# A change to a kernel

A Trainium2 kernel in Tile. Each change is traced through the code before it is run; then its result is given, and at the end why.

## The inputs

From the reference program:

~~~python
D_MODEL = 1024
BATCH = 1
SEQ = 512
DEPTH = 2
A_HEADS = 8
HEAD_DIM = 64
A_WIDTH = A_HEADS * HEAD_DIM
IDX_HEADS = 4
IDX_DIM = 64
TOPK_MAX = 256
Q_BLOCK = 128
ATTN_SCALE = HEAD_DIM ** -0.5
IDX_SCALE = (IDX_DIM ** -0.5) * (IDX_HEADS ** -0.5)
ROPE_THETA = 500000.0
ROT_DIM = HEAD_DIM // 4
B_HEADS = 4
B_DK = 32
B_DV = 64
B_KWIDTH = B_HEADS * B_DK
B_VWIDTH = B_HEADS * B_DV
GATE_RANK = 16
GATE_TAU = 16.0
CHUNK = 64
POOL_WINDOWS = (2, 4, 8, 16)
C_GROUPS = 4
C_GROUP_DIM = 64
C_WIDTH = C_GROUPS * C_GROUP_DIM
MIX_WIDTH = A_WIDTH + B_VWIDTH + C_WIDTH
SPLIT_SIZES = (
    A_WIDTH, A_WIDTH, A_WIDTH,
    IDX_HEADS * IDX_DIM, IDX_DIM, IDX_HEADS,
    B_KWIDTH, B_KWIDTH, B_VWIDTH, B_VWIDTH,
    GATE_RANK,
    C_WIDTH,
)
IN_WIDTH = sum(SPLIT_SIZES)
D_FF = 2816
CONV_WIDTH = 3
EPS = 1e-6
DEPTH_2 = 4
CTX_LEN = 256
GRID_W = 64
N_MIXERS = 3
N_SGU_LAYERS = (DEPTH_2 + 2) // 3
N_RWKV_LAYERS = (DEPTH_2 + 1) // 3
N_MLA_LAYERS = DEPTH_2 // 3
RMS_EPS = 1e-6
def setup_inputs(seed=0):
    out = dict(first_inputs(seed))
    for name, value in second_inputs(seed + 1).items():
        if name != "x":
            out[name + "_2"] = value
    return out
def setup_inputs(seed=0):
    import zlib
    import numpy as np
    out = dict(_drawn_inputs(seed))
    spreads = {}
    factors = {'b_gate': 8.0,
     'gla_norm_g': 5.362,
     'conv_b': 6.097,
     'ctx_2': 4.584,
     'c_ctx_2': 2.786,
     'sgu_gain_2': 8.0,
     'sgu_b_s_2': 8.0,
     'rwkv_w_lora1_2': 4.668,
     'rwkv_w_lora2_2': 4.92,
     'rwkv_a0_2': 8.0,
     'rwkv_k_k_2': 8.0,
     'rwkv_k_a_2': 8.0,
     'rwkv_ln_gain_2': 8.0,
     'rwkv_ln_bias_2': 8.0,
     'mla_q_norm_2': 8.0,
     'mla_kv_norm_2': 8.0,
     'mla_w_uq_2': 3.765,
     'mla_qk_gain_q_2': 8.0,
     'mla_qk_gain_k_2': 8.0}
    for name, (base, spread) in spreads.items():
        noise = np.random.default_rng([zlib.crc32(name.encode()), seed]).standard_normal(out[name].shape)
        drawn = base * np.exp(spread * noise) if base else spread * noise
        out[name] = __import__('jax').numpy.asarray(drawn.astype(out[name].dtype))
    for name, factor in factors.items():
        out[name] = (out[name] * factor).astype(out[name].dtype)
    return out
~~~

## The kernel

This version passes the check below. Parts that the changes do not touch are left out, as marked.

~~~python
# ... lines 1 to 5 stand in the diff
from concourse import mybir
from concourse.masks import make_identity
F32 = mybir.dt.float32
F32R = mybir.dt.float32r
I32 = mybir.dt.int32
U8 = mybir.dt.uint8
AF = mybir.ActivationFunctionType
ALU = mybir.AluOpType
AX = mybir.AxisListType
PSUM = bass.MemoryType.PSUM
D = 1024
KD = D // 128
S = 512
NCH = S // 128
C = 256
NEG = -1.0e30
class Net:
    def __init__(self, ctx, tc, ins):
        self.tc, self.nc, self.I = tc, tc.nc, ins
        nc = self.nc
        self.cp = ctx.enter_context(tc.tile_pool(name="cp", bufs=1))
# ... lines 27 to 29 left out
        self.ident = cp.tile([128, 128], F32, name="ident")
        make_identity(nc, self.ident)
# ... lines 32 to 43 left out
    def padded(self, pool, name, n):
        pads = [pool.tile([128, n + 8], F32, name=f"{name}{k}", bufs=1) for k in range(KD)]
# ... lines 46 to 49 left out
    def residual_tiles(self, pool, ctx_pool=None):
        if pool is not None:
            self.xpad, self.xT = self.padded(pool, "xT", S)
        if ctx_pool is not None:
            self.cpad, self.cT = self.padded(ctx_pool, "cT", C)
    @contextmanager
    def psum(self, na, nb, nw=0, nn=0):
        with ExitStack() as st:
            pool = lambda n, b: st.enter_context(self.tc.tile_pool(name=n, bufs=b, space=PSUM)) if b else None
            self.pa, self.pb, self.pw, self.pn = pool("pa", na), pool("pb", nb), pool("pw", nw), pool("pn", nn)
            yield
    def acc(self, shape=None):
        return self.pa.tile([128, 512], F32, tag="acc", name="acc")
    def wide(self):
        return self.pw.tile([128, 1024], F32, tag="wide", name="wide")
    def narrow(self):
        return self.pn.tile([128, 1024], F32, tag="narrow", name="narrow")
    def aux(self):
        return self.pb.tile([128, 512], F32, tag="aux", name="aux")
    def columns(self, name, parts, pool=None):
# ... lines 70 to 72 left out
        st = self.sp.tile([128, 128], F32, tag="colstage", name="colstage", bufs=1)
        at, where = 0, {}
        for key, cnt, ap in parts:
            nc.sync.dma_start(st[at:at + cnt, :], ap)
            where[key] = (at, cnt)
            at += cnt
        ps = self.aux()
        nc.tensor.transpose(ps[:, :n], st[:n, :], self.ident[:n, :n])
# ... lines 81 to 83 left out
    def wtile(self, srcs, kt, cols):
# ... lines 85 to 91 left out
        nc.scalar.copy(hi, raw)
# ... lines 93 to 105 left out
    def mm3(self, outs, w, h, first, last):
        mm = self.nc.tensor.matmul
        for n, (a, b) in enumerate(((w[0], h[0]), (w[0], h[1]), (w[1], h[0]))):
            for out, t0, t1 in outs:
                mm(out, lhsT=a, rhs=b[:, t0:t1], start=first and n == 0, stop=last and n == 2)
    def strip(self, outs, w, h, c0=0, m=128, first=True, last=True):
        for k, (hi, lo) in enumerate(w):
            self.mm3([(o[:m], t0, t1) for o, t0, t1 in outs], (hi[:, c0:c0 + m], lo[:, c0:c0 + m]), h[k],
                     first and k == 0, last and k == len(w) - 1)
# ... lines 115 to 118 left out
    def split(self, hi, lo, src, lo_eng=None):
        nc = self.nc
        nc.scalar.copy(hi, src)
        (lo_eng or nc.vector).tensor_tensor(lo, src, hi.bitcast(F32), ALU.subtract)
    def rsqrt(self, out, y, tmp_pool, w):
# ... lines 124 to 130 left out
        for _ in range(3):
# ... lines 132 to 135 left out
    def token_rs(self, tiles, width, pool, eps, nt, want_bc=True, tag=""):
# ... lines 137 to 139 left out
        for j, x in enumerate(tiles):
# ... lines 141 to 146 left out
        ps = self.aux()
# ... lines 148 to 157 left out
    def bcast_rows(self, rs, nt, pool, tag=""):
        nc = self.nc
        dg = pool.tile([128, nt, 128], F32, tag="t", name="rs_diag")
        nc.vector.tensor_tensor(dg, self.ident[:, None, :].to_broadcast([128, nt, 128]),
                                rs[:, :, None].to_broadcast([128, nt, 128]), ALU.mult)
        ps = self.aux()
# ... lines 164 to 167 left out
def load_tokens(net, src, nt, dst, pool):
    nc = net.nc
    st = []
    for c in range(nt):
        t = pool.tile([128, D], F32, tag=f"xst{c}", name="xst", bufs=1)
        nc.sync.dma_start(t, src[c * 128:(c + 1) * 128, :])
        st.append(t)
    for k in range(KD):
        ps = net.aux()
        for c in range(nt):
            nc.tensor.transpose(ps[:, c * 128:(c + 1) * 128], st[c][:, k * 128:(k + 1) * 128], net.ident)
        if k % 2:
            nc.scalar.copy(dst[k], ps[:, :nt * 128])
        else:
            nc.vector.tensor_copy(dst[k], ps[:, :nt * 128])
def store_tokens(net, src, nt, dst, pool):
    nc = net.nc
    for c in range(nt):
        o = pool.tile([128, D], F32, tag="ost", name="ost", bufs=2)
        for half in range(2):
            ps = net.aux()
            for j in range(4):
                k = half * 4 + j
                nc.tensor.transpose(ps[:, j * 128:(j + 1) * 128], src[k][:, c * 128:(c + 1) * 128], net.ident)
            if half:
                nc.scalar.copy(o[:, half * 512:half * 512 + 512], ps)
            else:
                nc.vector.tensor_copy(o[:, half * 512:half * 512 + 512], ps)
        nc.sync.dma_start(dst[c * 128:(c + 1) * 128, :], o)
# ... lines 197 to 200 left out
ROPE_THETA = 500000.0
# ... lines 202 to 211 left out
def rope_tables(net, cp):
    nc = net.nc
    inv = (np.float32(ROPE_THETA) ** (-(np.arange(0, 16, 2, dtype=np.float32)) / np.float32(16))).astype(np.float32)
# ... lines 215 to 219 left out
    for i in range(8):
        nc.vector.tensor_scalar(r[:, :, i:i + 1], pf[:, :, None], float(inv[i]), None, ALU.mult)
# ... lines 222 to 246 left out
class Block1:
    def __init__(self, net, cp):
        self.net, self.cp = net, cp
# ... lines 250 to 256 left out
        net, nc, cp = self.net, self.net.nc, self.cp
# ... lines 258 to 300 left out
        net, nc = self.net, self.net.nc
# ... lines 302 to 309 left out
    def layer(self, l, side=None):
        net, tc = self.net, self.net.tc
# ... lines 312 to 317 left out
    def attention(self, l, P, hp, ap):
        net, nc, I = self.net, self.net.nc, self.net.I
# ... lines 320 to 325 left out
        ps = net.acc()
# ... lines 327 to 329 left out
        ps = net.aux()
# ... lines 331 to 338 left out
        ps = net.aux()
# ... lines 340 to 366 left out
        def select():
            for i in range(1, NCH):
                L = (i + 1) * 128
                work = ap.tile([128, L], F32, name=f"work{i}", bufs=1)
                for h in range(IDX_H):
                    p0 = 64 * (h % 2)
# ... lines 373 to 422 left out
        def pooled_group():
            for j in range(2):
# ... lines 425 to 431 left out
                steps = ((1,), (1, 2)) if j == 0 else ((1, 2, 4), (1, 2, 4, 8))
# ... lines 433 to 449 left out
        def pooled_out():
            wpl = ap.tile([128, 2, 128], F32, name="wpl", bufs=1)
            nc.gpsimd.memset(wpl, 0.0)
            for g in range(4):
                p0 = 64 * (g % 2)
# ... lines 455 to 460 left out
                nc.vector.scalar_tensor_tensor(b, ps, P["ps"][:, j:j + 1], a.bitcast(F32), ALU.mult, ALU.subtract)
# ... lines 462 to 484 left out
    def softmax_attention(self, ap, qT, kT, v, bias, mix_tile):
        net, nc = self.net, self.net.nc
        units = [(pr, i, e) for pr in range(4) for i in range(NCH) for e in range(2)]
        def scores(pr, i, e):
            L = (i + 1) * 128
            p0 = 64 * e
# ... lines 491 to 502 left out
        def turned(s, sm, pr, i, e):
# ... lines 504 to 508 left out
            pt = net.acc()
# ... lines 510 to 515 left out
        def values(pT, pr, i, e):
            if (i, e) == (0, 0):
                po[pr] = net.aux()
            h = pr * 2 + e
            p0 = 64 * e
            for j in range(i + 1):
                nc.tensor.matmul(po[pr][p0:p0 + 64, i * 128:i * 128 + 128], lhsT=v[:, j, h * 64:h * 64 + 64],
                                 rhs=pT[:, j * 128:j * 128 + 128], start=(j == 0), stop=(j == i))
            if (i, e) == (NCH - 1, 1):
                a, b = mix_tile(pr)
                net.split(a, b, po[pr])
# ... lines 527 to 538 left out
    def gla(self, l, P, ap, tmp, idxT, qb, kb, vb, rb, mix_tile):
        net, nc, I = self.net, self.net.nc, self.net.I
# ... lines 541 to 544 left out
        ps = net.aux()
        nc.tensor.matmul(ps, lhsT=wg[64:80, :], rhs=idxT[64:80, :], start=True, stop=True)
# ... lines 547 to 557 left out
        A = [ap.tile([128, NCH, 128], F32, tag=f"gA{h}", name=f"gA{h}", bufs=1) for h in range(4)]
# ... lines 559 to 601 left out
        ps = net.aux()
# ... lines 603 to 606 left out
        st = None
        o = ap.tile([128, NCH, 256], F32, name="go", bufs=1)
        for c in range(NCH):
# ... lines 610 to 616 left out
            if c < NCH - 1:
                pu = net.aux()
                nc.tensor.matmul(pu[:, :256], lhsT=kdt[:, c * 128:c * 128 + 128], rhs=vb[:, c, :], start=True, stop=True)
                sn = ap.tile([128, 256], F32, tag="gst", name="gst", bufs=2)
# ... lines 621 to 646 left out
        net, nc, I = self.net, self.net.nc, self.net.I
# ... lines 648 to 683 left out
        for _ in side:
            pass
    def final_norm(self):
        net, nc = self.net, self.net.nc
        P = net.columns("fin", [("g", 8, net.I["final_norm_g"].rearrange("(r c) -> r c", c=128))])
        with net.tc.tile_pool(name="fin", bufs=3) as fp:
# ... lines 690 to 695 left out
class Block2:
    def __init__(self, net, cp, dram):
        self.net, self.cp, self.dram = net, cp, dram
# ... lines 699 to 718 left out
    def ada(self, i, pool):
        net, nc = self.net, self.net.nc
        W = net.I["ada_w_2"][i]
        m = self.mod[i] = self.cp.tile([128, 24, 2], F32, name=f"mod{i}")
        for g in range(6):
            ps = net.aux()
            for half in range(2):
                for q in range(2):
# ... lines 727 to 730 left out
                    for j in range(2):
                        p0 = 32 * (q * 2 + j)
# ... lines 733 to 745 left out
        net, nc = self.net, self.net.nc
# ... lines 747 to 768 left out
        for (ps, t0, t1), dst, j in zip(outs, (self.net.xT, self.net.cT), (0, 1)):
            nc.vector.scalar_tensor_tensor(dst[k], ps, m[:, 16 + k, j:j + 1], dst[k], ALU.mult, ALU.add)
    def sgu(self, i, j, with_ctx):
        net, nc, I = self.net, self.net.nc, self.net.I
# ... lines 773 to 854 left out
        net = self.net
# ... lines 856 to 869 left out
CH = 64
NS = (S + C) // CH
RK_EPS = 64e-5
DEC = -math.exp(-0.5)
def flip(ap, dim):
    a = [list(p) for p in ap.ap]
    st, n = a[dim]
    a[dim] = [-st, n]
    return bass.AP(tensor=ap.tensor, offset=ap.offset + st * (n - 1), ap=a)
def finish(gen):
    while True:
        try:
            next(gen)
        except StopIteration as e:
            return e.value
# ... lines 885 to 889 left out
def take(gen, n):
    for _ in range(n):
        if next(gen, gen) is gen:
            return
        yield
def weave(main, n, side):
    done = [0] * len(side)
    for i, _ in enumerate(main):
        for j, (g, m, *w) in enumerate(side):
            f0, f1 = w or (0.0, 1.0)
            while done[j] < m * min(1.0, ((i + 1) / n - f0) / (f1 - f0)):
                done[j] += 1
                next(g, None)
    for g, *_ in side:
        for _ in g:
            pass
class Rwkv:
    def __init__(self, b2, i):
        self.b2, self.net, self.i = b2, b2.net, i
        self.dp = b2.dram
# ... lines 910 to 914 left out
        self.ec = b2.cp.tile([128, KD, NS, 2], F32, name="rw_ec")
# ... lines 916 to 932 left out
    def head_scale(self, ap, sq, scale, eps, ps, wide):
        net, nc = self.net, self.net.nc
        n = NS // 2
        ps = ps()
# ... lines 937 to 946 left out
        nc.scalar.copy(rep, r[:, :, None].to_broadcast([128, 2 * n, 64]))
        yield
        w = wide()
        for c in range(n):
            o = w[c // 4][:, c % 4 * 128:c % 4 * 128 + 128] if isinstance(w, tuple) else w[:, c * 128:c * 128 + 128]
            nc.tensor.transpose(o, rep[:, 2 * c:2 * c + 2, :].rearrange("p e v -> p (e v)"), net.ident)
        yield
        return w if isinstance(w, tuple) else w[:, :2 * n * 64]
    def features(self):
        net, nc, I, i, tc = self.net, self.net.nc, self.net.I, self.i, self.net.tc
        b2, T = self.b2, S + C
        with tc.tile_pool(name="rwx", bufs=1) as xp:
            P = self.P = self.params(xp)
            m = b2.mod[i]
            xx = [xp.tile([128, T], F32, name=f"xx{k}") for k in range(KD)]
            for k in range(KD):
                nc.sync.dma_start(self.d["x"][k * 128:k * 128 + 128, :S], net.xT[k])
                nc.sync.dma_start(self.d["x"][k * 128:k * 128 + 128, S:], net.cT[k])
            hp = ((net.xT, net.xpad, S, 0), (net.cT, net.cpad, C, S))
            with tc.tile_pool(name="rwh", bufs=3) as ap:
                for j, (src, pad, n, t0) in enumerate(hp):
                    rs, bc = net.token_rs(src, D, ap, EPS, n // 128, tag=str(j))
                    for k in range(KD):
# ... lines 970 to 975 left out
            with tc.tile_pool(name="rwa", bufs=6) as ap:
# ... lines 977 to 987 left out
                nc.vector.memset(self.reset.rearrange("p (c t) -> p c t", t=CH)[:, :, 0:1], 0.0)
                w_in, l1, al1 = I["rwkv_w_in_2"][0], I["rwkv_w_lora1_2"][0], I["rwkv_a_lora1_2"][0]
                strips = 0
                for name, c in (("hw", 4), ("ha", 5), ("k", 1), ("r", 0), ("v", 2), ("z", 3)):
                    xs = []
                    for k in range(KD):
# ... lines 994 to 997 left out
                        for src, _, n, t0 in hp:
                            nc.vector.scalar_tensor_tensor(t[:, t0:t0 + n], xx[k][:, t0:t0 + n], mu, src[k], ALU.mult, ALU.add)
                        nc.scalar.copy(hi, t)
                        (nc.vector if c >= 4 and k % 2 else nc.gpsimd).tensor_tensor(lo, t, hi.bitcast(F32), ALU.subtract)
                        xs.append((hi, lo))
                    for f in range(1 if c >= 4 else KD):
                        if c >= 4:
                            src = (l1, al1)[c - 4]
                            hi, lo = net.wtile([(0, src[0]), (64, src[1])], KD, 128)
                            w = [(hi[:, k], lo[:, k]) for k in range(KD)]
# ... lines 1008 to 1018 left out
    def feature_out(self, name, f, ps):
        net, nc, ap = self.net, self.net.nc, self.ap
        rows = slice(f * 128, f * 128 + 128)
# ... lines 1022 to 1024 left out
        if name == "ha":
            nc.scalar.copy(self.ha, ps)
            return
        st = ap.tile([128, S + C], F32, tag="rst", name="rst", bufs=2)
# ... lines 1029 to 1031 left out
        else:
            nc.scalar.copy(st, ps)
        nc.sync.dma_start(self.d[name][rows, :], st)
        if name == "v":
            for d in range(2):
                src = st
                if d:
                    src = ap.tile([128, S + C], F32, tag="f", name="vflip")
                    nc.gpsimd.tensor_copy(src[:, :S], flip(st[:, :S], 1))
                    nc.gpsimd.tensor_copy(src[:, S:], flip(st[:, S:], 1))
                w = net.narrow()
                for c in range(NS // 2):
                    nc.tensor.transpose(w[:, c * 128:c * 128 + 128], src[:, c * 128:c * 128 + 128], net.ident)
                vt = ap.tile([128, NS // 2, 128], F32, tag="kq", name="vt", bufs=1)
                nc.scalar.copy(vt.rearrange("p c f -> p (c f)"), w[:, :S + C])
                for c0, n, r0 in ((0, 4, C), (4, 2, 0)):
                    nc.sync.dma_start(self.d["vt"][d, r0:r0 + n * 128, rows].rearrange("(c p) f -> p c f", p=128), vt[:, c0:c0 + n, :])
    def operands(self, f):
        net, nc, ap, P = self.net, self.net.nc, self.ap, self.P
        T = S + C
        rows = slice(f * 128, f * 128 + 128)
# ... lines 1053 to 1064 left out
        for dst, h, wl, b0 in ((th, self.hw, w2, 0), (ta, self.ha, a2, 16)):
            for t0, n in ((0, S), (S, C)):
# ... lines 1067 to 1069 left out
                for d in range(2):
                    nc.scalar.activation(dst[d][:, t0:t0 + n], ps[:, 512 * d:512 * d + n], AF.Tanh, scale=0.5, bias=col(self.hb, b0 + d * 8 + f))
        sq = tmp()
        nc.scalar.activation(sq, kt, AF.Square, scale=col(P["kk"], f))
        hs = finish(self.head_scale(ap, sq, 1.0, 1e-12, net.aux, net.narrow))
# ... lines 1075 to 1077 left out
        ch = lambda t: t.rearrange("p (s t) -> p s t", t=CH)
        for d in range(2):
            kd = ap.tile([128, T], F32, tag="kd", name="kd", bufs=2)
            kds.append(kd)
# ... lines 1082 to 1089 left out
            else:
                nc.vector.tensor_tensor_scan(flip(b, 1), self.reset, flip(ld, 1), 0.0, ALU.mult, ALU.add)
            nc.gpsimd.tensor_tensor(ld, b, ld, ALU.subtract)
            ar = ap.tile([128, NS, 2, CH], F32, tag="st_ar", name="st_ar", bufs=1)
            for t0, n, s0 in ((0, S, 4), (S, C, 0)):
                o = ar[:, s0:s0 + n // CH, 1]
                nc.scalar.activation(o if d == 0 else flip(flip(o, 1), 2), ch(b[:, t0:t0 + n]), AF.Exp)
            nc.vector.tensor_copy(self.ec[:, f, :, d], ar[:, :, 1, CH - 1])
            nc.scalar.activation(ld, ld, AF.Exp)
            nc.scalar.activation(b, b, AF.Exp, scale=-1.0)
            bk = ap.tile([128, NS, 2, CH], F32, tag="st_bk", name="st_bk", bufs=1)
            for t0, n, s0 in ((0, S, 4), (S, C, 0)):
                s1 = s0 + n // CH
                i_ = lambda t: ch(t[:, t0:t0 + n])
                o_ = lambda t: t if d == 0 else flip(flip(t, 1), 2)
                nc.vector.tensor_tensor(o_(ar[:, s0:s1, 0]), i_(ld), i_(kq), ALU.mult)
                nc.vector.tensor_tensor(o_(ar[:, s0:s1, 1]), o_(ar[:, s0:s1, 1]), i_(rt), ALU.mult)
                nc.vector.scalar_tensor_tensor(o_(bk[:, s0:s1, 0]), i_(ta[d]), 0.5, i_(b), ALU.mult, ALU.mult)
                nc.gpsimd.tensor_tensor(o_(bk[:, s0:s1, 1]), i_(kd), i_(b), ALU.mult)
            nc.sync.dma_start(self.d["ar"][d, rows, :], ar.rearrange("p s q t -> p (s q t)"))
            r0 = f * 128
            nc.sync.dma_start(self.d["bk"][d, r0:r0 + 64, :], bk[0:64].rearrange("p s q t -> p (s q t)"))
            dst = self.d["bk"][d, r0 + 64:r0 + 128, :].rearrange("p (s q t) -> p s q t", q=2, t=CH)
            for q in range(2):
                nc.sync.dma_start(dst[:, :, 1 - q, :], bk[64:128, :, q, :])
# ... lines 1115 to 1117 left out
    def bonus(self, f):
        net, nc, ap = self.net, self.net.nc, self.ap
        T = S + C
        rows = slice(f * 128, f * 128 + 128)
# ... lines 1122 to 1125 left out
        ps = net.narrow()
# ... lines 1127 to 1129 left out
        nc.sync.dma_start(self.d["bonus"][rows, :], v)
    def scan(self):
        net, nc, I, tc = self.net, self.net.nc, self.net.I, self.net.tc
        T = S + C
        for k in range(KD):
            nc.sync.dma_start(net.xT[k], self.d["x"][k * 128:k * 128 + 128, :S])
            nc.sync.dma_start(net.cT[k], self.d["x"][k * 128:k * 128 + 128, S:])
        with tc.tile_pool(name="rwk", bufs=1) as kp, tc.tile_pool(name="rwb", bufs=3) as ap, net.weight_pool(1, 1, 1):
            self.kp, self.ap = kp, ap
            P = self.P = self.params(kp)
            self.mask = kp.tile([128, 2, 64], F32, name="rmask")
            nc.gpsimd.memset(self.mask, 1.0)
            for e in range(2):
                for q, op in ((0, ALU.is_gt), (1, ALU.is_ge)):
                    v = self.mask[64 * e:64 * e + 64, q, :]
# ... lines 1145 to 1239 stand in the diff
        A = ap.tile([96, 32, 32], F32, tag="invA", name="invA", bufs=1)
        nc.sync.dma_start(A, cur["md"])
        Tm = ap.tile([96, 32, 32], F32, tag="invT", name="invT", bufs=1)
        eng = nc.gpsimd
        eng.memset(Tm, 0.0)
        eng.memset(bass.AP(tensor=Tm.tensor, offset=Tm.offset, ap=[list(Tm.ap[0]), [33, 32]]), 1.0)
        yield
        for j in range(31):
            n = 31 - j
            pr = ap.tile([96, 256], F32, tag="invP", name="invP", bufs=1)
            pv = pr[:, :n * (j + 1)].rearrange("p (i c) -> p i c", c=j + 1)
            eng.tensor_tensor(pv, A[:, j, j + 1:32][:, :, None].to_broadcast([96, n, j + 1]),
                              Tm[:, j, 0:j + 1][:, None, :].to_broadcast([96, n, j + 1]), ALU.mult)
            eng.tensor_tensor(Tm[:, j + 1:32, 0:j + 1], Tm[:, j + 1:32, 0:j + 1], pv, ALU.subtract)
            yield
# ... lines 1255 to 1261 stand in the diff
            nc.sync.dma_start(T1[64 * e:64 * e + 32], self.blocks(mt[1], e, 0))
            for h in range(2):
                q = 64 * e + 32 * h
                nc.sync.dma_start(TF[q:q + 32, :, 32 * h:32 * h + 32], self.blocks(mt[0], e, h))
            nc.gpsimd.memset(TF[64 * e + 32:64 * e + 64, :, 0:32], 0.0)
# ... lines 1267 to 1278 stand in the diff
            for e in range(2):
                bq = slice(64 * e + 32, 64 * e + 64)
                nc.scalar.copy(W[bq].rearrange("p a b -> p (a b)"), pw[bq, :256])
            yield
            pz = net.acc()
            for x in range(8):
                for e in range(2):
                    a, bq = slice(64 * e, 64 * e + 32), slice(64 * e + 32, 64 * e + 64)
                    nc.tensor.matmul(pz[a, x * 32:x * 32 + 32], lhsT=W[bq, x, :], rhs=TF[bq, g * 8 + x, 32:64],
                                     start=True, stop=True, tile_position=(64 * e + 32, 64 * e))
            yield
# ... lines 1290 to 1309 stand in the diff
        ps = cur["A", s] = self.net.aux()
        h = [slice(0, 64), slice(64, 128)]
        for d in range(2):
            for e in range(2):
                self.net.nc.tensor.matmul(ps[h[e], d * 64:d * 64 + 64], lhsT=G[h[1 - e], e, d, s % 4, 0, :], rhs=VU[h[1 - e], e, d, s % 4, :],
                                          start=d == 0, stop=s == 0, skip_group_check=True)
    def step(self, k, cur, s):
# ... lines 1317 to 1376 stand in the diff
        yield
        for p, t0, t1 in zip(ps, (0, S), (S, T)):
            nc.vector.tensor_tensor(y[:, t0:t1], y[:, t0:t1], p[:, :t1 - t0], ALU.subtract)
        yield
        sq = ap.tile([128, T], F32, tag="f", name="ysq")
        nc.scalar.activation(sq, y, AF.Square)
        yield
        hs = yield from self.head_scale(ap, sq, 1.0 / 64, RK_EPS, net.acc, lambda: (net.acc(), net.acc()))
        z, bonus = (ap.tile([128, T], F32, tag="f", name="ld_" + n) for n in "zb")
        nc.sync.dma_start(bonus, self.d["bonus"][rows, :])
        nc.sync.dma_start(z, self.d["z"][rows, :])
        for p, t0, t1 in zip(hs, (0, S), (S, T)):
            nc.vector.tensor_tensor(y[:, t0:t1], y[:, t0:t1], p[:, :t1 - t0], ALU.mult)
        yield
        nc.scalar.activation(y, y, AF.Identity, scale=col(P["lg"], k), bias=col(P["lb"], k))
        yield
        nc.gpsimd.tensor_tensor(y, y, bonus, ALU.add)
        yield
        nc.vector.scalar_tensor_tensor(y, y, 0.5, z, ALU.mult, ALU.mult)
        yield
        yh = ap.tile([128, T], F32R, tag="yh", name="yh", bufs=1)
        yl = ap.tile([128, T], F32R, tag="yl", name="yl", bufs=1)
        net.split(yh, yl, y, nc.gpsimd)
        yield
        for f in range(KD):
            if f % 4 == 0:
                hi, lo = net.wtile([(0, net.I["rwkv_w_out_2"][0][rows, f * 128:f * 128 + 512])], 1, 512)
            a, b = net.acc(), net.acc()
            outs = [(a, 0, S), (b[:, :C], S, T)]
            net.strip(outs, [(hi[:, 0], lo[:, 0])], [(yh, yl)], c0=f % 4 * 128)
            yield
            self.b2.residual(self.i, f, outs)
# ... lines 1409 to 1411 left out
NT2 = (S + C) // 128
def axial_tables():
    row = np.repeat(np.arange(S // 64, dtype=np.float32), 64)
    colp = np.tile(np.arange(64, dtype=np.float32), S // 64)
    inv = (np.float32(10000.0) ** (-np.arange(16, dtype=np.float32) / np.float32(16))).astype(np.float32)
    ang = np.concatenate([row[:, None] * inv, colp[:, None] * inv], axis=-1).astype(np.float32)
    f = lambda a: np.ascontiguousarray(np.tile(a.T.astype(np.float32), (4, 1)))
    return f(np.cos(ang)), f(np.sin(ang))
class Mla:
    def __init__(self, b2, i):
        self.b2, self.net, self.i = b2, b2.net, i
    def run(self):
        net, nc, I, tc = self.net, self.net.nc, self.net.I, self.net.tc
        i, T = self.i, S + C
# ... lines 1426 to 1428 left out
        with ExitStack() as es:
# ... lines 1430 to 1436 left out
            for j, n in enumerate(("mla_qk_gain_q_2", "mla_qk_gain_k_2")):
# ... lines 1438 to 1442 left out
            for b in range(4):
                src = b ^ 1
                nc.vector.tensor_scalar(perm[:, 32 * b:32 * b + 32], net.ident[:, 32 * src:32 * src + 32], -1.0 if b % 2 == 0 else 1.0, None, ALU.mult)
# ... lines 1446 to 1453 left out
            with net.psum(6, 2), tc.tile_pool(name="mla1", bufs=3) as ap:
                hT = self.b2.hidden(i, ap, ap, True)
                raw = [ap.tile([128, T], F32, name=f"ckr{k}", bufs=1) for k in range(2)]
                for k in range(2):
                    outs = self.b2.both(True)
                    net.strip(outs, net.wcols(w_in[:, 768 + k * 128:896 + k * 128], 128), hT)
                    for ps, t0, t1 in outs:
                        nc.scalar.copy(raw[k][:, t0:t1], ps[:, :t1 - t0])
# ... lines 1462 to 1468 left out
                ps = net.aux()
# ... lines 1470 to 1473 left out
                ps = net.aux()
                for c in range(NT2):
                    nc.tensor.transpose(ps[:, c * 64:c * 64 + 64], kr[:, c * 128:c * 128 + 128], net.ident[0:64, 0:64])
                nc.scalar.copy(krt.rearrange("p c d -> p (c d)"), ps[:, :NT2 * 64])
                self.normed(raw, ckv, cols["kvn"], 256, ((0, NCH), (NCH, 2)), ap)
                rawq = [ap.tile([128, S], F32, name=f"cqr{k}", bufs=1) for k in range(6)]
                for k in range(6):
                    ps = net.acc()
                    net.strip([(ps, 0, S)], net.wcols(w_in[:, k * 128:k * 128 + 128], 128), hT)
                    nc.scalar.copy(rawq[k], ps)
                for h in range(MH):
                    ps = net.acc()
# ... lines 1486 to 1494 left out
    def normed(self, raw, out, gain, width, parts, pool):
        net, nc = self.net, self.net.nc
        for c0, nt in parts:
            t0, t1 = c0 * 128, (c0 + nt) * 128
            rs, bc = net.token_rs([r[:, t0:t1] for r in raw], width, pool, EPS, nt, tag="m")
            for k, r in enumerate(raw):
                nc.vector.scalar_tensor_tensor(r[:, t0:t1], r[:, t0:t1], gain[:, k:k + 1], bc, ALU.mult, ALU.mult)
                net.split(out[k][0][:, t0:t1], out[k][1][:, t0:t1], r[:, t0:t1])
    def rotate(self, perm, src, dst, pool, p):
        net, nc = self.net, self.net.nc
        ps = net.aux()
# ... lines 1506 to 1508 left out
        nc.vector.tensor_tensor(dst, src, self.cos[:p], ALU.mult)
        nc.vector.tensor_tensor(dst, dst, t[:p], ALU.add)
    def heads(self, ap, cq, ckv, krt, kr2, zd, gr, gn, perm):
        net, nc, I, i = self.net, self.net.nc, self.net.I, self.i
        T = S + C
# ... lines 1514 to 1516 left out
        def project(p, os):
            for k2 in range(2):
                hi, lo = net.wtile([(0, w_out[p * 256:p * 256 + 256, k2 * 512:k2 * 512 + 512])], 2, 512)
                for k in range(4):
                    ps = net.acc()
                    net.strip([(ps, 0, S)], r3(hi, lo, 2), os, c0=k * 128)
                    self.b2.residual(i, k2 * 4 + k, [(ps, 0, S)])
        for p in range(MH // 2):
# ... lines 1525 to 1529 left out
            for c in range(NT2):
                ps = net.acc()
# ... lines 1532 to 1537 left out
                nc.scalar.copy(kn[:, c], p4[:, :, 0, :])
            nc.vector.tensor_tensor(k2, k2, kr2[:, :, None].to_broadcast([128, NT2, 2]), ALU.add)
# ... lines 1540 to 1546 left out
            nc.gpsimd.tensor_tensor(krs, krt[:, :, None, :].to_broadcast([128, NT2, 2, 64]), rk[:, :, :, None].to_broadcast([128, NT2, 2, 64]), ALU.mult)
            KT = []
            for e in range(3):
                kh = ap.tile([128, T], F32R, tag=f"KTh{e}", name=f"KTh{e}")
                kl = ap.tile([128, T], F32R, tag=f"KTl{e}", name=f"KTl{e}", bufs=1)
                for t0, t1 in ((0, S), (S, T)):
                    ps = net.aux()
                    for c in range(t0 // 128, t1 // 128):
                        src = kn[:, c, e] if e < 2 else krs[:, c].rearrange("p e d -> p (e d)")
                        nc.tensor.transpose(ps[:, c * 128 - t0:c * 128 - t0 + 128], src, net.ident)
                    net.split(kh[:, t0:t1], kl[:, t0:t1], ps[:, :t1 - t0])
                KT.append((kh, kl))
            qh, sqs = [], []
            for e in range(3):
# ... lines 1561 to 1565 left out
                ps = net.acc()
# ... lines 1567 to 1569 left out
                sqs.append(sq)
                a = ap.tile([128, S], F32R, tag=f"qh{e}", name="qh", bufs=1)
                b = ap.tile([128, S], F32R, tag=f"ql{e}", name="ql", bufs=1)
                qh.append((a, b))
# ... lines 1574 to 1585 left out
                qh.append((a, b))
            ps = net.aux()
            for c in range(NCH):
                ct = slice(c * 128, c * 128 + 128)
                nc.tensor.matmul(ps[:, c * 2:c * 2 + 2], lhsT=sqs[2][:, ct], rhs=self.halves, start=True, stop=False, skip_group_check=True)
                for e in range(2):
                    nc.tensor.matmul(ps[:, c * 2 + e:c * 2 + e + 1], lhsT=sqs[e][:, ct], rhs=net.ones[:, 0:1], start=False, stop=True, skip_group_check=True)
# ... lines 1593 to 1602 left out
            for e in range(2):
                h64 = slice(64 * e, 64 * e + 64)
                pt = net.acc()
# ... lines 1606 to 1658 left out
def network(tc, *args):
    I = dict(zip(_INS + _CONSTS, args))
    out = args[-1]
    with ExitStack() as ctx:
        net = Net(ctx, tc, I)
        dram = ctx.enter_context(tc.tile_pool(name="dram", bufs=1, space=bass.MemoryType.DRAM))
        cp = ctx.enter_context(tc.tile_pool(name="b2c", bufs=1))
        net.residual_tiles(ctx.enter_context(tc.tile_pool(name="res", bufs=1)))
        with net.psum(4, 4), net.weight_pool(), tc.tile_pool(name="b1c", bufs=1) as b1c:
# ... lines 1668 to 1674 left out
        net.residual_tiles(None, ctx.enter_context(tc.tile_pool(name="resc", bufs=1)))
        with net.psum(6, 2), tc.tile_pool(name="ldc", bufs=1) as lp:
            load_tokens(net, I["ctx_2"][0], 2, net.cT, lp)
        b2.run()
        with net.psum(6, 2), tc.tile_pool(name="st", bufs=1) as lp:
            store_tokens(net, net.xT, NCH, out[0], lp)
def kernel(**inputs):
# ... lines 1682 to 1687 left out
    for name in _INS + _CONSTS:
        a = np.ascontiguousarray(host[name])
        arrays["in_" + name] = a
        args.append(nc.dram_tensor("in_" + name, a.shape, mybir.dt.from_np(a.dtype), kind="ExternalInput").ap())
    args.append(nc.dram_tensor("out_x", (1, S, D), F32, kind="ExternalOutput").ap())
# ... lines 1693 to 1696 left out
~~~

## The check

Each version is built for the chip and then run in the instruction-level simulator with its race detector on. The run must end, and the outputs must be finite and agree with the reference within bounds. A version can fail by a data race, a semaphore race, a deadlock, NaN or inf, wrong values, a read of memory that it has not written, or a refusal by the build. The simulator fills memory that was never written with NaN and refuses most reads of bytes that still belong to an earlier tile. Tile gives a tile its slot at its first write; tiles of one tag take their slots in the order in which the code first writes them, while other ready work may be reordered; a deadlock over slots is found when the kernel is built.

## Change 1, to the kernel above

~~~diff
--- before.py
+++ after.py
@@ -1,5 +1,6 @@
 import math
 from contextlib import ExitStack, contextmanager
+from itertools import zip_longest
 import numpy as np
 import concourse.bass as bass
 import concourse.tile as tile
@@ -1145,95 +1146,126 @@
                     nc.gpsimd.affine_select(v, v, [[1, 64]], op, 0.0, base=0, channel_multiplier=-1)
             self.bones = self.head_blocks(kp, 1.0, "bones")
             self.bavg = self.head_blocks(kp, 1.0 / 64, "bavg")
-            self.groups = 0
+            self.slot = 0
             cur = [{} for k in range(KD)]
             finish(self.pairs(0, cur[0]))
-            weave(self.inverse(0, cur[0]), 47, [(self.pairs(1, cur[1]), 31)])
-            for _ in self.products(0, 0, cur[0]):
-                pass
-            out = None
-            for k in range(KD):
-                side = [(self.ahead(k, cur), 36)]
-                if out is not None:
-                    side += [(take(out, 12), 12, 0.0, 0.3), (out, 8, 0.3, 1.0)]
-                if k + 1 < KD:
-                    inv = self.inverse(k + 1, cur[k + 1])
-                    side += [(take(inv, 33), 33, 0.0, 0.5), (inv, 14, 0.7, 1.0)]
-                if k + 2 < KD:
-                    side.append((self.pairs(k + 2, cur[k + 2]), 31))
-                weave(self.steps(k, cur[k]), 6 * NS, side)
-                out = self.output(k, cur[k])
-            for _ in out:
-                pass
-    def ahead(self, k, cur):
-        for n in range(3 * k + 1, 3 * k + 4):
-            while self.groups < n - 1:
+            weave(self.inverse(0, cur[0]), 47, [(self.pairs(1, cur[1]), 16)])
+            ahead = self.ahead(cur)
+            next(ahead)
+            for p in range(KD + 1):
+                side = [(take(ahead, 36), 36)]
+                if p > 1:
+                    out = self.output(p - 2, cur[p - 2])
+                    side += [(take(out, 12), 12, 0.0, 0.4), (out, 8, 0.4, 1.0)]
+                if p + 1 < KD:
+                    side += [(self.inverse(p + 1, cur[p + 1]), 47, 0.0, 0.95)]
+                if p + 2 < KD:
+                    side.append((self.pairs(p + 2, cur[p + 2]), 16))
+                weave(self.lanes(p, cur), 36, side)
+            finish(self.output(KD - 1, cur[KD - 1]))
+    def lanes(self, p, cur):
+        for s in range(6):
+            self.slot = 6 * p + s
+            steps = [self.step(k, cur[k], t) for k, t in ((p, s), (p - 1, s + 6)) if 0 <= k < KD]
+            for _ in zip_longest(*steps):
                 yield
-            if n // 3 < KD:
-                yield from self.products(n // 3, n % 3, cur[n // 3])
+    def ahead(self, cur):
+        for at, k, g in sorted((6 * k + 4 * g, k, g) for k in range(KD) for g in range(3)):
+            while self.slot < at - 2:
+                yield
+            yield from self.products(k, g, cur[k])
     def load_two(self, name, k, g, d, bufs):
         t = self.ap.tile([128, 4, 2, CH], F32, tag=name, name=name, bufs=bufs)
         self.net.nc.sync.dma_start(t.rearrange("p s q x -> p (s q x)"), self.d[name[:2]][d, k * 128:k * 128 + 128, g * 512:g * 512 + 512])
         return t
+    def load_both(self, name, k, g, bufs):
+        t = self.ap.tile([128, 2, 4, 2, CH], F32, tag=name, name=name, bufs=bufs)
+        self.net.nc.sync.dma_start(t.rearrange("p d s q x -> p d (s q x)"),
+                                   self.d[name[:2]][:, k * 128:k * 128 + 128, g * 512:g * 512 + 512].rearrange("d p x -> p d x"))
+        return t
     def products(self, k, g, cur):
         net, nc, ap = self.net, self.net.nc, self.ap
-        ar = [self.load_two("ar2", k, g, d, 4) for d in range(2)]
-        VU = ap.tile([128, 2, 2, 4, CH], F32, tag="VU", name="VU", bufs=2)
+        hf = [slice(0, 64), slice(64, 128)]
+        bk = self.load_both("bk2", k, g, 1)
+        ar = self.load_both("ar2", k, g, 3)
+        VU = ap.tile([128, 2, 2, 4, CH], F32, tag="VU", name="VU", bufs=3)
         for e in range(2):
             self.load_values(VU[64 * (1 - e):64 * (1 - e) + 64, e], k, e, g * C, 4)
-        TK = ap.tile([128, 2, 2, 4, CH], F32, tag="TK", name="TK", bufs=2)
-        cur["TK", g], cur["ar", g], cur["VU", g] = TK, ar, VU
-        bks = [self.load_two("bk2", k, g, d, 2) for d in range(2)]
-        yield
-        pt = [net.acc(), net.acc()]
-        for d, bk in enumerate(bks):
+        TK = ap.tile([128, 2, 2, 4, CH], F32, tag="TK", name="TK", bufs=3)
+        G = ap.tile([128, 2, 2, 4, 2, CH], F32, tag="G", name="G", bufs=3)
+        cur["TK", g], cur["ar", g], cur["VU", g], cur["G", g] = TK, ar, VU, G
+        yield
+        for d in range(2):
+            pk = net.acc()
             for s in range(4):
                 for e in range(2):
-                    h = slice(64 * e, 64 * e + 64)
+                    nc.tensor.matmul(pk[hf[1 - e], 128 * s:128 * s + 128], lhsT=bk[hf[e], d, s, 1 - e, :],
+                                     rhs=ar[hf[e], d, s].rearrange("p q x -> p (q x)"), start=True, stop=True)
+            yield
+            for e in range(2):
+                h = hf[1 - e]
+                nc.vector.tensor_tensor(G[h, e, d], pk[h].rearrange("p (s q t) -> p s q t", q=2, t=CH),
+                                        self.mask[h, None].to_broadcast([64, 4, 2, CH]), ALU.mult)
+            yield
+        pb = net.acc()
+        for d in range(2):
+            for s in range(4):
+                for e in range(2):
                     c = 256 * d + 64 * s
-                    nc.tensor.transpose(pt[e][:, c:c + 64], bk[h, s].rearrange("p q x -> p (q x)"), net.ident[h, h])
-            yield
+                    nc.tensor.matmul(pb[hf[e], c:c + 64], lhsT=bk[hf[e], d, s, e, :], rhs=ar[hf[e], d, s, 1, :], start=True, stop=True)
+        yield
         for e in range(2):
-            nc.scalar.copy(TK[:, e].rearrange("p d s t -> p (d s t)"), pt[e])
-        yield
+            h = hf[e]
+            nc.vector.tensor_tensor(G[h, e, :, :, 1].rearrange("p d s t -> p (d s) t"), pb[h].rearrange("p (x t) -> p x t", t=CH),
+                                    self.mask[h, None, 1].to_broadcast([64, 8, CH]), ALU.mult)
+        yield
+        for e in range(2):
+            pt = net.acc()
+            for d in range(2):
+                for s in range(4):
+                    c = 256 * d + 64 * s
+                    nc.tensor.transpose(pt[:, c:c + 64], bk[hf[e], d, s].rearrange("p q x -> p (q x)"), net.ident[hf[e], hf[e]])
+            yield
+            nc.scalar.copy(TK[:, e].rearrange("p d s t -> p (d s t)"), pt)
+            yield
     def load_values(self, dst, k, e, r0, n):
         v = self.d["vt"]
         for d in range(2):
             src = v[d, r0:r0 + n * CH, k * 128 + 64 * e:k * 128 + 64 * e + 64].rearrange("(s p) v -> p s v", p=CH)
             self.net.nc.sync.dma_start(dst[:, d], src)
     @staticmethod
-    def blocks(t, e, h, g=None):
+    def blocks(t, e, h):
         p0 = (e * 2 + h) * 24
-        return (t[p0:p0 + 24] if g is None else t[p0 + 8 * g:p0 + 8 * g + 8]).rearrange("x j i -> j x i")
+        return t[p0:p0 + 24].rearrange("x j i -> j x i")
     def pairs(self, k, cur):
         net, nc, ap = self.net, self.net.nc, self.ap
         hf = [slice(0, 64), slice(64, 128)]
-        md = cur["md"] = self.dp.tile([96, 32, 32], F32, tag="rw_md", name="rw_md", bufs=3)
         gd = [(g, d) for g in range(3) for d in range(2)]
         load = lambda i: (self.load_two("bk1", k, *gd[i], 2), self.load_two("ar1", k, *gd[i], 2))
         nxt = load(0)
+        M = cur["M"] = ap.tile([128, 3, 2, 4, CH], F32, tag="M", name="M", bufs=2)
         yield
         for i, (g, d) in enumerate(gd):
             bk, ar = nxt
             if i < 5:
                 nxt = load(i + 1)
             if d == 0:
-                G = cur["G", g] = ap.tile([128, 2, 2, 4, 2, CH], F32, tag="G", name="G", bufs=7)
-            pg = [net.acc(), net.acc()]
+                pg = net.acc()
             for s in range(4):
-                for e, f in ((0, 0), (1, 1), (0, 1), (1, 0)):
-                    nc.tensor.matmul(pg[e][hf[f], 128 * s:128 * s + 128], lhsT=bk[hf[e], s, f, :],
-                                     rhs=ar[hf[e], s].rearrange("p q x -> p (q x)"), start=True, stop=True)
-                yield
-            for e in range(2):
-                nc.vector.tensor_tensor(G[:, e, d], pg[e].rearrange("p (s q t) -> p s q t", q=2, t=CH),
-                                        self.mask[:, None].to_broadcast([128, 4, 2, CH]), ALU.mult)
+                for e in range(2):
+                    c = 256 * d + 64 * s
+                    nc.tensor.matmul(pg[hf[e], c:c + 64], lhsT=bk[hf[e], s, e, :], rhs=ar[hf[e], s, 0, :], start=True, stop=True)
             yield
             if d:
-                for e in range(2):
-                    for h in range(2):
-                        q = 64 * e + 32 * h
-                        nc.sync.dma_start(self.blocks(md, e, h, g), G[q:q + 32, e].rearrange("p d s q t -> p (d s) q t")[:, :, 0, 32 * h:32 * h + 32])
+                nc.vector.tensor_tensor(M[:, g].rearrange("p d s t -> p (d s) t"), pg.rearrange("p (x t) -> p x t", t=CH),
+                                        self.mask[:, None, 0].to_broadcast([128, 8, CH]), ALU.mult)
+            yield
+        md = cur["md"] = self.dp.tile([96, 32, 32], F32, tag="rw_md", name="rw_md", bufs=3)
+        for e in range(2):
+            for h in range(2):
+                q = 64 * e + 32 * h
+                nc.sync.dma_start(self.blocks(md, e, h), M[q:q + 32].rearrange("p g d s t -> p (g d s) t")[:, :, 32 * h:32 * h + 32])
+        yield
     def inverse(self, k, cur):
         net, nc, ap = self.net, self.net.nc, self.ap
         mt = self.dp.tile([2, 96, 32, 32], F32, tag="rw_mt", name="rw_mt", bufs=2)
@@ -1255,7 +1287,7 @@
         nc.scalar.activation(A, Tm.rearrange("p i c -> p c i"), AF.Copy, scale=-1.0)
         nc.sync.dma_start(mt[0], A)
         nc.sync.dma_start(mt[1], Tm)
-        TA = cur["TT"] = ap.tile([128, 3, 2, 4, CH], F32, tag="TT", name="TT", bufs=2)
+        TA = cur["TT"] = ap.tile([128, 3, 2, 4, CH], F32, tag="TT", name="TT", bufs=3)
         T1 = ap.tile([128, 24, 32], F32, tag="T1", name="T1", bufs=1)
         TF = TA.rearrange("p g d s t -> p (g d s) t")
         for e in range(2):
@@ -1267,12 +1299,12 @@
         for _ in range(8):
             yield
         for g in range(3):
-            XF = cur["G", g].rearrange("p e d s q t -> p e (d s) q t")
+            M = cur["M"][:, g].rearrange("p d s t -> p (d s) t")
             pw = net.acc()
             for x in range(8):
                 for e in range(2):
                     a, bq = slice(64 * e, 64 * e + 32), slice(64 * e + 32, 64 * e + 64)
-                    nc.tensor.matmul(pw[bq, x * 32:x * 32 + 32], lhsT=XF[a, e, x, 0, 32:64], rhs=T1[a, g * 8 + x, :],
+                    nc.tensor.matmul(pw[bq, x * 32:x * 32 + 32], lhsT=M[a, x, 32:64], rhs=T1[a, g * 8 + x, :],
                                      start=True, stop=True, tile_position=(64 * e, 64 * e + 32))
             yield
             W = ap.tile([128, 8, 32], F32, tag="invW", name="invW", bufs=2)
@@ -1290,20 +1322,6 @@
             for e in range(2):
                 a = slice(64 * e, 64 * e + 32)
                 nc.scalar.activation(TF[a, g * 8:g * 8 + 8, 32:64], pz[a, :256].rearrange("p (x c) -> p x c", c=32), AF.Copy, scale=-1.0)
-            yield
-    def steps(self, k, cur):
-        cur["y"] = self.ap.tile([128, 2, S + C], F32, tag="yacc", name="yacc", bufs=2)
-        cur["st"] = None
-        self.values(cur, 0)
-        for s in range(NS):
-            yield from self.urgent(self.step(k, cur, s))
-            if s % 4 == 3:
-                self.groups += 1
-    def urgent(self, gen):
-        while True:
-            with self.net.tc.high_priority():
-                if next(gen, gen) is gen:
-                    return
             yield
     def values(self, cur, s):
         G, VU = cur["G", s // 4], cur["VU", s // 4]
@@ -1317,60 +1335,63 @@
         net, nc, ap = self.net, self.net.nc, self.ap
         g, q = s // 4, s % 4
         G, TK, ar, VU = (cur[n, g] for n in ("G", "TK", "ar", "VU"))
-        TT, st = cur["TT"], cur["st"]
         h = [slice(0, 64), slice(64, 128)]
         de = [(d, e) for d in range(2) for e in range(2)]
-        ps = cur["A", s]
-        py = net.aux()
+        if s == 0:
+            cur["y"] = ap.tile([128, S + C], F32, tag="yacc", name="yacc", bufs=3)
+            cur["st"] = None
+            self.values(cur, 0)
+        TT, st, ps = cur["TT"], cur["st"], cur.pop(("A", s))
+        mm = lambda o, d, e, a, b, last=True: nc.tensor.matmul(ps[h[e], o * 128 + d * 64:o * 128 + d * 64 + 64], lhsT=a, rhs=b,
+                                                               start=False, stop=last, skip_group_check=True)
+        part = lambda o: ps[:, o * 128:o * 128 + 128].rearrange("p (d v) -> p d v", v=64)
         if st is not None:
             for d, e in de:
-                nc.tensor.matmul(ps[h[e], d * 64:d * 64 + 64], lhsT=ar[d][h[e], q, 0, :], rhs=st[h[e], d, :], start=False, stop=True, skip_group_check=True)
-        yield
-        rh = ap.tile([128, 2, 64], F32, tag="rh", name="rh", bufs=2)
-        nc.vector.tensor_copy(rh, ps[:, :128].rearrange("p (d v) -> p d v", v=64))
-        if st is not None:
-            for d, e in de:
-                nc.tensor.matmul(py[h[e], d * 64:d * 64 + 64], lhsT=st[h[e], d, :], rhs=ar[d][h[e], q, 1, :], start=d == 0, stop=False, skip_group_check=True)
-        yield
-        ps = net.aux()
-        for d, e in de:
-            nc.tensor.matmul(ps[h[e], d * 64:d * 64 + 64], lhsT=TT[h[e], g, d, q, :], rhs=rh[h[e], d, :], start=True, stop=True)
-        yield
-        p3 = ps[:, :128].rearrange("p (d v) -> p d v", v=64)
-        nc.scalar.copy(VU[h[0], 0, :, q, :], p3[h[0]])
-        nc.vector.tensor_copy(VU[h[1], 1, :, q, :], p3[h[1]])
+                mm(0, d, e, ar[h[e], d, q, 0, :], st[h[e], d, :])
+        yield
+        rh = ap.tile([128, 2, 64], F32, tag="rh", name="rh", bufs=3)
+        nc.vector.tensor_copy(rh, part(0))
         if s < NS - 1:
             self.values(cur, s + 1)
         yield
+        for d, e in de:
+            mm(2, d, e, TT[h[e], g, d, q, :], rh[h[e], d, :])
+        yield
+        nc.scalar.copy(VU[h[0], 0, :, q, :], part(2)[h[0]])
+        nc.vector.tensor_copy(VU[h[1], 1, :, q, :], part(2)[h[1]])
+        yield
         if s < NS - 1:
-            pu = net.aux()
             for d, e in de:
-                nc.tensor.matmul(pu[h[e], d * 64:d * 64 + 64], lhsT=TK[:, e, d, q, :], rhs=VU[:, e, d, q, :], start=True, stop=True)
-        yield
-        if s < NS - 1:
-            sn = ap.tile([128, 2, 64], F32, tag="st", name="st", bufs=2)
-            u3 = pu[:, :128].rearrange("p (d v) -> p d v", v=64)
+                mm(3, d, e, TK[:, e, d, q, :], VU[:, e, d, q, :])
+            sn = ap.tile([128, 2, 64], F32, tag="st", name="st", bufs=6)
             ec = self.ec[:, k, s, :, None].to_broadcast([128, 2, 64])
             if st is not None:
-                nc.vector.tensor_tensor(sn, u3, st, ALU.add)
+                nc.vector.tensor_tensor(sn, part(3), st, ALU.add)
                 nc.vector.tensor_tensor(sn, sn, ec, ALU.mult)
             else:
-                nc.vector.tensor_tensor(sn, u3, ec, ALU.mult)
+                nc.vector.tensor_tensor(sn, part(3), ec, ALU.mult)
             cur["st"] = sn
+        yield
         for d, e in de:
-            nc.tensor.matmul(py[h[e], d * 64:d * 64 + 64], lhsT=VU[:, e, d, q, :], rhs=G[:, e, d, q, 1, :], start=st is None and d == 0, stop=True, skip_group_check=True)
+            if st is not None:
+                mm(1, d, e, st[h[e], d, :], ar[h[e], d, q, 1, :], False)
+            mm(1, d, e, VU[:, e, d, q, :], G[:, e, d, q, 1, :])
         for d in range(2):
             c = (8 + (s if d == 0 else 3 - s)) if s < 4 else (s - 4 if d == 0 else 11 - s)
-            dst = cur["y"][:, d, c * 64:c * 64 + 64]
-            nc.scalar.copy(flip(dst, 1) if d else dst, py[:, d * 64:d * 64 + 64])
+            dst = cur["y"][:, c * 64:c * 64 + 64]
+            if d:
+                dst = flip(dst, 1)
+            if s in (2, 3) or s >= 8:
+                nc.vector.tensor_tensor(dst, dst, part(1)[:, d], ALU.add)
+            else:
+                nc.scalar.copy(dst, part(1)[:, d])
         yield
     def output(self, k, cur):
         net, nc, ap, P = self.net, self.net.nc, self.ap, self.P
         T = S + C
         rows = slice(k * 128, k * 128 + 128)
         col = lambda t, j: t[:, j:j + 1]
-        nc.gpsimd.tensor_tensor(cur["y"][:, 0], cur["y"][:, 0], cur["y"][:, 1], ALU.add)
-        y = cur["y"][:, 0]
+        y = cur["y"]
         ps = [net.acc(), net.acc()]
         for p, t0, t1 in zip(ps, (0, S), (S, T)):
             nc.tensor.matmul(p[:, :t1 - t0], lhsT=self.bavg, rhs=y[:, t0:t1], start=True, stop=True)
~~~

### Trace

1. Hunks in order.
- Import: adds `zip_longest`.
- `scan`: `self.groups` becomes `self.slot`. The full drain of `products(0, 0, cur[0])` is replaced by one `next(ahead)`. The loop becomes `p in range(KD + 1)`, with two lanes.
- `lanes`, `load_both`: new; `ahead`: rewritten. Schedule keys are `6 * k + 4 * g`.
- `products`: now computes `G` (bufs 3). `bk2` is [128,2,4,2,64] with 1 buf, `ar2` the same shape with 3 bufs, `VU` and `TK` get 3 bufs. PSUM tiles are `pk`, `pb`, `pt`, all `acc`.
- `pairs`: writes only `M` [128,3,2,4,64] (bufs 2), then four DMAs into `md`.
- `inverse`: `TT` gets bufs 3 and `pw` reads `M`.
- `steps` and `urgent` are removed. `step` uses one aux bank in four 128-column parts. `st` gets bufs 6, `rh` 3, `yacc` 3 at [128,768].
- `output`: `y = cur["y"]`, without the add of two directions.

2. Space. G falls from 7 × 8192 to 3 × 8192 (-32768). `ar2` goes from 8192 to 12288 (+4096). VU adds 4096, TK 4096, M 12288 and TT 6144. `yacc` goes from 12288 to 9216 (-3072). `rh` adds 512 and `st` 2048. `bk2` stays at 4096. The sum is -2560 bytes per partition, so this pool does not grow.

3. PSUM flags in `step`. `values` opens a bank with `start=d == 0`, once for partitions 0-63 and once for 64-127. The Trainium skill (PSUM) says such a start clears the bits of the whole 2 KiB bank on the quadrants written. Parts 1, 2 and 3 (columns 128-511) therefore have clear bits, and a `start=False` matmul overwrites there first. In part 1 the `st` product overwrites and `VU` adds; at s=0 `VU` overwrites. In part 0 the `ar`/`st` product adds to the `values` product. All as intended.

4. Do the two directions of `y` land properly?
- s=0: forward writes c=8 and backward 11. s=1: 9 and 10.
- s=2: forward adds to 10, backward to 9. s=3: 11 and 8.
- s=4..7: forward writes 0..3, backward 7..4.
- s=8: adds to 4 and 3. s=11: adds to 7 and 0.
Every add meets a chunk already written, and every chunk gets one copy and one add. `if s in (2, 3) or s >= 8` matches this.

5. Coverage of `G`. The old tile had `pg[e][hf[f]]`. The new `pk[hf[1 - e]]` supplies `G[hf[1-e], e, d]` for both q. `pb[hf[e]]` supplies `G[hf[e], e, :, :, 1]`. Readers are `values`, with `G[h[1 - e], e, d, s % 4, 0, :]`, and `step`, with `G[:, e, d, q, 1, :]`. Only `G[hf[e], e, :, :, 0]` stays empty, and its former readers, `inverse` and the DMAs of `pairs` into `md`, now take `M`. Once `products` has run to its end, coverage is complete.

6. Yield counts. `step` yields 6 times, so a slot is 6 main segments and p has 36. `products` yields: load (index 0), pk d0 (1), G d0 (2), pk d1 (3), G d1 (4), pb (5), G second half (6), pt (7), TK copy (8), pt (9), TK copy (10). That is 11.

7. Middle trip. The sorted keys run 0, 4, 6, 8, 10, 12, ... A group with key `at` starts when slot = at-2 and advances once after each main segment. Index 4 falls in segment 4 of slot at-2. The crossing read, `values(cur, s + 1)` in segment 1 of slot at-1, comes after both G halves it needs. TK is done at index 10, segment 4 of slot at-1, before its use in slot `at`. For buffers, the group three earlier has key at-6 and last use in slot at-3, so three slots suffice. The steady state is ordered.

8. First trip. Before the loop the code runs `ahead = self.ahead(cur)` and `next(ahead)`. With slot 0 and key 0, `while self.slot < at - 2` is 0 < -2, false, so `products(0, 0, cur[0])` runs to its first `yield`. By then it has issued loads of `bk`, `ar` and `VU`, and only the `tile()` calls for `TK` and `G`. Does anything advance it further before the first step?

9. `weave` has `for i, _ in enumerate(main)`, so the main generator moves before any side. `side = [(take(ahead, 36), 36)]` only builds a generator. Main segment 0 at p=0 is `lanes`, whose list holds only `step(0, cur[0], 0)`, since k=-1 is filtered out. That step, with `s == 0`, calls `self.values(cur, 0)` before its first yield. `values` issues four matmuls with `lhsT=G[h[1 - e], e, d, 0, 0, :]`. The first writer of this G, the `tensor_tensor` after pk d0, is index 2, reached after main segment 1.

10. Could another line have filled that G? The new `pairs(0)` writes `bk`, `ar`, `M` and `md`, and `inverse(0)` writes `A`, `Tm`, `pr`, `mt`, `TT`, `T1` and `W`, beside PSUM tiles. Neither names `G`. It is also the first G tile of its tag, so no earlier tile holds data under it. Dependencies follow trace order, and the later write becomes a write after the read, so reordering cannot put it first. The old code drained `for _ in self.products(0, 0, cur[0])`, and that drain is gone.

11. Same place, further reads. Segment 4 of step 0 reads `TK[:, e, d, q, :]` after only index 4 has run, and TK's first copy is index 8. Step 0's segment 1 reads G for s=1, both d, after index 2, when only d=0 is written. These are repeats of the same fault.

12. Remaining places. `load_both` has matching shapes, partition first. `M` has 2 bufs: M(k) is read by `inverse(k)` during p=k-1 while `pairs(k+1)` fills the other. `yacc` spans three values of p with three slots. Two lanes hold up to four aux banks; the PSUM sizes for this phase are left out, so nothing is concluded there.

13. Weighing. The flag scheme, the `y` chunks and the steady schedule hold. The start-up does not: `values(cur, 0)` reads the first `G` while `products(0, 0)` is stopped at its first yield, on every schedule. The forecast is a read of never-written memory. NaN in the output would be its consequence if the read were let through.

Verdict before the run: it reads memory that it has not written, or goes out of bounds (chance of passing: 4 in 100).

### Result

The version read memory that it had not written, or went out of bounds.

~~~text
RuntimeError: Attempt to read data for sbuf tensor G_21618 (id: 2943) accessed memory that's potentially conflicting with
  - xsl_20327 (line 997, 
~~~

## Trying a fix

Steps 8, 9 and 11 found this fault. G_21618 (id 2943) is the `G` they name; xsl_20327, to which line 997 belongs, likely held its bytes earlier; the rest is cut. `next(ahead)` becomes the 11 advances counted in step 6, which also fill `TK`.

~~~diff
--- before.py
+++ after.py
@@ -1152,5 +1152,5 @@
             weave(self.inverse(0, cur[0]), 47, [(self.pairs(1, cur[1]), 16)])
             ahead = self.ahead(cur)
-            next(ahead)
+            finish(take(ahead, 11))
             for p in range(KD + 1):
                 side = [(take(ahead, 36), 36)]
~~~

Eleven advances bring `products(0, 0)` to its last yield, so all of `G` that is read, and `TK`, are written before slot 0. The next advance waits for slot 2, where key 4 starts on time, and three buffers still suffice. No tile or byte is added. The risk is a fault so far hidden behind the first read, in the one-bank accumulation of `step` or in the left-out PSUM sizes; the traced order makes that unlikely. Chance of passing: 88 in 100.

The patched version passed the check.

The run confirms that `finish(take(ahead, 11))` cures the fault in the simulator; the patched version was not run on a chip. It gives up the overlap of group 0's remaining products with step 0, as the removed drain had done; the two lanes and the later overlap stay. No other printed place needs mending. The run took all hunks together, so none is proven alone.

## Why change 1 failed

Tile derives dependencies in the order the code issues instructions, so a read issued before a tile's first writer has no write of that tile to wait for.

Before the change, `finish(self.pairs(0, cur[0]))` had filled `G`, and the drain of `products` had filled `TK`, both before the first `steps`.

A chip would be harmed too (not run): the matmuls would take leftover bytes as weights.

The trace in hindsight. The forecast of the fault was right. Step 9 decided it, with step 8.

Step 11 is false in "after index 2, when only d=0 is written": segment 1 runs after index 1, when no part of `G` is written; index 2 comes after segment 1, as step 9 says. Its `TK` count holds.

Step 10 is false in "no earlier tile holds data under it": being the first tile of its tag does not keep `G` off bytes that an earlier tile under another name had used. Its other points hold.

Step 13 is too narrow in "NaN in the output would be its consequence": leftover bytes of an earlier tile need not be NaN.

The patched version's pass bears out, in the simulator, the flags of step 3, the `y` chunks of step 4 and the eleven-yield schedule of step 7, whose yields the patch leaves alone. Step 12 left PSUM sizes open on unprinted lines; that pass shows that they suffice.

To carry over. When a drained generator becomes a few `next` calls in a software pipeline, count its yields up to the last write of the bytes that each reader takes and compare with that reader at trip 0, remembering which generator the weaver advances first.
